# A change to a kernel

A Trainium2 kernel in raw Bass. Each change is traced through the code before it is run; then its result is given, and at the end why.

## The inputs

From the reference program:

~~~python
D_MODEL = 1024
BATCH = 1
SEQ = 512
DEPTH = 1
N_FOURIER_GROUPS = 4
FOURIER_GROUP_DIM = 128
FOURIER_WIDTH = N_FOURIER_GROUPS * FOURIER_GROUP_DIM
DIL_PATTERNS = ((128, 1), (512, 4), (2048, 16))
N_DIL_GROUPS = 3
HEADS_PER_DIL_GROUP = 4
DIL_HEAD_DIM = 64
DIL_HEADS = N_DIL_GROUPS * HEADS_PER_DIL_GROUP
DIL_WIDTH = DIL_HEADS * DIL_HEAD_DIM
DIL_OUT_WIDTH = HEADS_PER_DIL_GROUP * DIL_HEAD_DIM
MEM_LEN = 256
MEM_HEADS = 4
MEM_HEAD_DIM = 128
MEM_WIDTH = MEM_HEADS * MEM_HEAD_DIM
N_BRANCHES = 3
COL_A_END = FOURIER_WIDTH
COL_B_END = COL_A_END + 3 * DIL_WIDTH
COL_C_END = COL_B_END + MEM_WIDTH
COL_TOTAL = COL_C_END + N_BRANCHES * D_MODEL
REL_BUCKETS = 32
REL_MAX_DIST = 1024
PEER_HEADS = 8
PEER_KEYS = 128
PEER_EXPERTS = PEER_KEYS * PEER_KEYS
PEER_QUERY_DIM = 128
PEER_HALF = PEER_QUERY_DIM // 2
PEER_TOPK = 16
PEER_CHUNK = 128
ALPHA = (2.0 * DEPTH) ** 0.25
BETA = (8.0 * DEPTH) ** -0.25
LN_EPS = 1e-5
NEG_INF = -1e30
_drawn_inputs = setup_inputs
def setup_inputs(seed: int = 0) -> dict:
    key = jax.random.key(seed)
    ks = jax.random.split(key, 24)
    f32 = jnp.float32
    def nrm(k, shape, scale):
        return jax.random.normal(k, shape, f32) * scale
    return {
        "x": nrm(ks[0], (BATCH, SEQ, D_MODEL), 1.0),
        "mem": nrm(ks[1], (BATCH, MEM_LEN, D_MODEL), 1.0),
        "rel_bias": nrm(ks[2], (REL_BUCKETS, DIL_HEADS), 0.5),
        "ln0_g": 1.0 + nrm(ks[3], (D_MODEL,), 0.02),
        "ln0_b": nrm(ks[4], (D_MODEL,), 0.02),
        "w_in": nrm(ks[5], (DEPTH, D_MODEL, COL_TOTAL), D_MODEL ** -0.5),
        "b_in": nrm(ks[6], (DEPTH, COL_TOTAL), 0.02),
        "w_a": nrm(ks[7], (DEPTH, FOURIER_WIDTH, D_MODEL), FOURIER_WIDTH ** -0.5),
        "w_b": nrm(ks[8], (DEPTH, DIL_OUT_WIDTH, D_MODEL), DIL_OUT_WIDTH ** -0.5),
        "w_c": nrm(ks[9], (DEPTH, MEM_WIDTH, D_MODEL), MEM_WIDTH ** -0.5),
        "w_mem_kv": nrm(ks[10], (DEPTH, D_MODEL, 2 * MEM_WIDTH), D_MODEL ** -0.5),
        "w_o": nrm(ks[11], (DEPTH, D_MODEL, D_MODEL), BETA * D_MODEL ** -0.5),
        "ln1_g": 1.0 + nrm(ks[12], (DEPTH, D_MODEL), 0.02),
        "ln1_b": nrm(ks[13], (DEPTH, D_MODEL), 0.02),
        "w_pq": nrm(ks[14], (DEPTH, D_MODEL, PEER_HEADS * PEER_QUERY_DIM), D_MODEL ** -0.5),
        "sub_keys1": nrm(ks[15], (DEPTH, PEER_KEYS, PEER_HALF), PEER_HALF ** -0.5),
        "sub_keys2": nrm(ks[16], (DEPTH, PEER_KEYS, PEER_HALF), PEER_HALF ** -0.5),
        "u_tab": nrm(ks[17], (DEPTH, PEER_EXPERTS, D_MODEL), D_MODEL ** -0.5),
        "v_tab": nrm(ks[18], (DEPTH, PEER_EXPERTS, D_MODEL), BETA),
        "ln2_g": 1.0 + nrm(ks[19], (DEPTH, D_MODEL), 0.02),
        "ln2_b": nrm(ks[20], (DEPTH, D_MODEL), 0.02),
    }
def setup_inputs(seed=0):
    import zlib
    import numpy as np
    out = dict(_drawn_inputs(seed))
    spreads = {}
    factors = {'b_in': 3.191, 'ln2_g': 2.836, 'ln2_b': 2.949}
    for name, (base, spread) in spreads.items():
        noise = np.random.default_rng([zlib.crc32(name.encode()), seed]).standard_normal(out[name].shape)
        drawn = base * np.exp(spread * noise) if base else spread * noise
        out[name] = __import__('jax').numpy.asarray(drawn.astype(out[name].dtype))
    for name, factor in factors.items():
        out[name] = (out[name] * factor).astype(out[name].dtype)
    return out
~~~

## The kernel

This version passes the check below. Parts that the changes do not touch are left out, as marked.

~~~python
from contextlib import ExitStack
import math
import numpy as np
import concourse.bass as bass
from concourse import mybir
F32 = mybir.dt.float32
F32R = mybir.dt.float32r
F16 = mybir.dt.float16
U32 = mybir.dt.uint32
I32 = mybir.dt.int32
ALU = mybir.AluOpType
ACT = mybir.ActivationFunctionType
AX = mybir.AxisListType
P = 128
# ... lines 15 to 18 left out
GT = 2
GW = GT * P
DK = D // P
# ... lines 22 to 26 left out
BUCKETS = 32
# ... lines 28 to 40 left out
KEYS = 128
# ... lines 42 to 47 left out
GN = len(GATHER) * HEADS
STEPS = DN + GN
ROWS = 5
TAB_RING = 3
KEY_ROWS = KEYS
CHUNKS = 2
CW = KEYS // CHUNKS
BT = 8
BI = 4
BATCHES = GW // BT
# ... lines 58 to 62 left out
YO_PAIRS, TAIL_PAIRS = 44, 48
TOP_PAIRS = 8
NORM_PAIRS = 6
REST_PAIRS = 30
TOP_LATE, TOP_SOON, LATEST = 46, 53, 116
X_PAIRS = (22, 0)
V_PAIRS = (100, PAIRS_IN - TAIL_PAIRS - NORM_PAIRS - TOP_PAIRS - REST_PAIRS - sum(X_PAIRS) - 100)
SUM_FROM = TAIL_PAIRS + NORM_PAIRS + TOP_PAIRS + REST_PAIRS - LAG
SUMMED = range(SUM_FROM, SUM_FROM + X_PAIRS[0])
# ... lines 72 to 77 stand in the diff
YO_UNITS = 24
HELD, EXP_AT = 48, 40
ZA, QK, VV, QC, GA = range(0, 2), range(2, 8), range(8, 11), range(11, 13), range(13, 25)
SPLIT = list(QK) + list(QC)
PAIRS = TILES * DIL_HEADS
BRANCH_ORDER = [(2 * jj + i, b) for jj in range(DK // 2) for b in range(3) for i in range(2)]
BRANCH_AT = {key: n for n, key in enumerate(BRANCH_ORDER)}
SIGS = 4
# ... lines 86 to 93 left out
def x_pairs(c, b):
    return chunk_pairs(c) + X_PAIRS[c] * b // BATCHES
def v_pairs(c, i):
    return x_pairs(c, BATCHES) + V_PAIRS[c] * i // CW
def by_vector(n):
    return n - max(0, min(n, SUMMED.stop) - SUMMED.start)
class Units:
    def __init__(self):
        self.index, self.bank, self.reader, self.ordinal, self.before = {}, {}, {}, {}, {}
# ... lines 103 to 105 left out
    def add(self, key, reader, bank=None, width=1):
        if bank is None:
            bank, self.turn = self.turn, (self.turn + 1) % BANKS
        self.before[key] = {self.owner[b] for b in range(bank, bank + width)} - {None}
        for b in range(bank, bank + width):
            self.owner[b] = key
        self.index[key], self.bank[key], self.reader[key] = len(self.index), bank, reader
        self.emptied[reader] += 1
        self.ordinal[key] = self.emptied[reader]
# ... lines 115 to 126 left out
def query_units(g):
    out = [(("h1T", tile, q), "act") for tile in GROUPS[g] for q in range(2)]
    for n in range(HEADS):
        out.append((("Q", g, n), "act"))
        if n >= 1:
            out += score_units(g, n - 1)
    return out + score_units(g, HEADS - 1)
def tail_units():
    first, second = gate_units(0), gate_units(1)
    return (first + out_units(0) + second[:EARLY_NEXT] + query_units(0) + second[EARLY_NEXT:] + out_units(1)
            + query_units(1))
def dense_units():
    out = []
    for e in range(CW):
# ... lines 141 to 152 stand in the diff
    for m in range(2):
        for q in range(2):
            u.add(("memT", m, q), "act")
    for n in range(4):
        u.add(("kT", n), "act")
    for c in range(2):
        for m in range(2):
            u.add(("vm", c, m), "act")
# ... lines 161 to 178 left out
    u.add(("S0", 0), "act", bank=0, width=2)
# ... lines 180 to 184 left out
    for i in range(PAIRS + 1):
        if i + 1 < PAIRS:
            u.add(("S0", i + 1), "act", bank=2 * ((i + 1) % 2), width=2)
        if i == PAIRS:
            for n, (key, reader) in enumerate(tail[:EARLY_GATES]):
                u.add(key, reader, bank=n)
        if i >= 1:
            u.add(("O", i - 1), "dve", bank=6 + i % 2)
        if i < PAIRS:
            u.add(("T0", i), "act", bank=4)
            u.add(("T1", i), "dve", bank=5)
    u.turn = EARLY_GATES
    for key, reader in tail[EARLY_GATES:]:
# ... lines 198 to 206 stand in the diff
def chunk_of(key):
    what, g = key[0:2]
    if what == "h1T":
        return None
    if what == "G":
        return "in", GA[0] + 4 * key[3] + key[2] // 2, g
    if what == "Yo":
        return "abc"[key[3]], key[2] // 2, g
# ... lines 215 to 217 left out
def chunk_plan():
    c = []
    for n in range(4):
        c.append((("kv", n), ("kT", 2 * n + 1) if n < 2 else ("vm", n - 2, 1)))
    for n in list(ZA) + list(QK):
        c.append((("in", n), ("z", 2 * n + 1)))
    for n in QC:
        c.append((("in", n), ("z", 2 * n + 1)))
    for n in VV:
        c.append((("in", n), ("v", n - VV[0], TILES - 1)))
    final = {}
    for key, _ in tail_units():
# ... lines 230 to 234 left out
    for i, (key, last) in enumerate(c):
        slot = i % RING if i < late else (i - late) % LATE_RING
        loads[slot] = loads.get(slot, 0) + 1
        out.append((key, last, slot, held.get(slot), 16 * loads[slot]))
        held[slot] = last
    return out, late
def build(nc, x, mem, rel_bias, ln0_g, ln0_b, w_in, b_in, w_a, w_b, w_c, w_mem_kv, w_o,
# ... lines 242 to 245 left out
    gates_kept = nc.dram_tensor("gates_kept", [CW // GRP, P, GW // KEPT, GRP * KEPT], F32).ap()
    h_kept = nc.dram_tensor("h_kept", [P, GT * D], F32).ap()
# ... lines 248 to 252 left out
    with ctx:
# ... lines 254 to 267 left out
        def at(kb, size):
            return arena[:, kb * K:(kb + size) * K]
        h = at(0, 16).rearrange("p (r d) -> p r d", r=TILES)
        hT = at(16, 16).rearrange("p (k s) -> p k s", k=DK)
        gains = at(32, 8).rearrange("p (a d) -> p a d", a=2)
        slot01 = at(40, 16).rearrange("p (s k n) -> p s k n", s=2, k=DK)
        o_0 = at(56, 5).rearrange("p (k s) -> p k s", k=10)
        merged = at(66, 12).rearrange("p (k s) -> p k s", k=DK)
        sig = at(78, 6).rearrange("p (b s) -> p b s", b=SIGS)
        part = at(84, 3).rearrange("p (b s) -> p b s", b=2)
        qT = at(61, 3).rearrange("p (b s) -> p b s", b=2)
        scores = [at(170, 16).rearrange("p (s k) -> p s k", s=GN), at(88, 16).rearrange("p (s k) -> p s k", s=DN)]
        u_ring = at(104, 4 * ROWS).rearrange("p (j d) -> p j d", j=ROWS)
        v_ring = at(124, 4 * ROWS).rearrange("p (j d) -> p j d", j=ROWS)
        ut_ring = at(144, 4 * TAB_RING).rearrange("p (j k e) -> p j k e", j=TAB_RING, k=DK)
# ... lines 283 to 288 stand in the diff
        hotg = [t.rearrange("p (g i e t) -> p g i e t", g=BT // BI, i=2, t=BI)
                for t in (vt_ring[:, TAB_RING - 1, :].bitcast(F16), hotg_1[:])]
        kept = at(170, 8).rearrange("p (j e t) -> p j e t", j=2, t=KEPT)
        gates_back = [t.rearrange("p (q e t) -> p q e t", e=GRP, t=KEPT) for t in (at(8, 8), at(170, 8))]
        slot23 = at(162, 16).rearrange("p (s k n) -> p s k n", s=2, k=DK)
        o_1 = at(146, 15).rearrange("p (k s) -> p k s", k=10)
        zT = at(106, 32).rearrange("p (t s) -> p t s", t=16)
        kT = at(138, 4).rearrange("p (t s) -> p t s", t=4)
        vm = at(142, 4).rearrange("p (m n) -> p m n", m=2)
        v_sb = at(94, 12).rearrange("p (r n) -> p r n", r=TILES)
        B0 = DIL_HEADS * TABLES * P
        bias = arena[:, 66 * K:66 * K + B0].rearrange("p (h j m) -> p h j m", h=DIL_HEADS, j=TABLES)
        prob = at(84, 8).rearrange("p (b k) -> p b k", b=2)
        probT = at(178, 8).rearrange("p (b j q) -> p b j q", b=2, j=8)
        zaT = at(66, 8).rearrange("p (g s) -> p g s", g=4)
        pq = at(74, 16).rearrange("p (r g c) -> p r g c", r=TILES, g=4)
# ... lines 305 to 309 left out
        mask = hT[0:DIL_HEADS, 0:5, :].rearrange("p a b -> p (a b)")[:, 0:TABLES * DELTAS]
        beta = at(56, 10)[0:DIL_HEADS, 0:TABLES * DELTAS]
        o = [o_0, o_1]
        h_back = u_ring[:, 0:GT, :]
        iota_w = at(182, 2).bitcast(U32).rearrange("p (e t) -> p e t", t=BI)
# ... lines 315 to 321 left out
        stats = sb("stats", [P, GT, 2, 6])
# ... lines 323 to 334 left out
        iota_x = sb("iota_x", [P, KEYS, BI], F16)
# ... lines 336 to 342 left out
        keyT = sb("keyT", [P, GW // BI, 2, BI], F16)
        gateT = at(168, 2).bitcast(F16)[:, 0:2 * GW].rearrange("p (g i t) -> p g i t", i=2, t=BI)
        scaled = early[:, 256:512].rearrange("p (i t) -> p i t", i=2)
        diag = at(169, 1).rearrange("p (j n) -> p j n", j=2)
        ps = ctx.enter_context(nc.psum_tensor("ps", [P, BANKS, 512], F32))
        summed_ps = ps[:, 0:2, :].rearrange("p a (b c) -> p (a b) c", c=P)
        y_ps = ps[:, 2:6, :].rearrange("p (r a) b -> p r (a b)", r=GT)
# ... lines 350 to 364 left out
        ut_landed = [sem(f"ut_landed{j}") for j in range(TAB_RING)]
        vt_landed = [sem(f"vt_landed{j}") for j in range(TAB_RING)]
        vt_used = sem("vt_used")
# ... lines 368 to 371 left out
        coef_ready, diag_ready, v_summed, drained = sem("coef_ready"), sem("diag_ready"), sem("v_summed"), sem("drained")
        spilled, gates_out = sem("spilled"), [sem(f"gates_out{j}") for j in range(2)]
        gates_landed, regated = [sem(f"gates_landed{j}") for j in range(2)], sem("regated")
        h_out, h_in, h_scaled = sem("h_out"), sem("h_in"), sem("h_scaled")
        out_ready, out_stored = sem("out_ready"), sem("out_stored")
        def bank(key, lo=0, hi=512):
            return ps[:, units.bank[key], lo:hi]
# ... lines 379 to 383 left out
        def wait_done(eng, key):
            eng.wait_ge(emptied[units.reader[key]], units.ordinal[key])
        def tokens(g):
            return slice(GROUPS[g][0] * P, GROUPS[g][0] * P + WIDTHS[g])
        def attended_of(r):
            return o[0] if r == 0 else o[1][:, :, (r - 1) * P:r * P]
        def query(g, n):
            return qT[:, (g * HEADS + n) % 2, 0:WIDTHS[g]]
        def score_of(s):
            g, i = divmod(s, DN)
            return scores[g][:, i, :]
        def landed_at(n):
            return 16 * (n // ROWS + 1)
        def split_chunk(n):
            slot = chunk_at["in", n][2]
            m = SPLIT.index(n)
            high = w_high[m % 2 if n in QK else m - len(QK) + 2]
            return high, slot01[:, slot] if slot < 2 else slot23[:, slot - 2], w_low[slot]
        def quads(ap):
            return ap.rearrange("p (a b) -> p a b", a=4)
        block = ctx.enter_context(nc.Block())
        @block.sync
        def _(sp):
# ... lines 407 to 442 left out
            def u_table(e):
                if e >= TAB_RING:
                    wait_full(sp, ("S", e - TAB_RING))
                sp.dma_start(ut_ring[:, e % TAB_RING], u_cols[e]).then_inc(ut_landed[e % TAB_RING], 16)
            def v_table(e):
                if e >= TAB_RING:
                    sp.wait_ge(vt_used, e - TAB_RING + 1)
                sp.dma_start(vt_ring[:, e % TAB_RING, :], v_tab[0, e * KEYS:(e + 1) * KEYS, :]
                             ).then_inc(vt_landed[e % TAB_RING], 16)
            for e in range(TAB_RING):
                u_table(e)
            sp.wait_ge(h1_ready, TILES)
            sp.dma_start(h_kept.rearrange("p (r d) -> p r d", r=GT), h[:, GT:TILES, :]).then_inc(h_out, 16)
            sp.dma_start(gains[:, 0, :], row(ln2_g[0])).then_inc(ln2_in, 16)
            sp.dma_start(gains[:, 1, :], row(ln2_b[0])).then_inc(ln2_in, 16)
            wait_full(sp, ("Q", 1, HEADS - 1))
            for e in range(TAB_RING - 1):
                v_table(e)
            for e in range(TAB_RING, CW + TAB_RING):
                u_table(e)
            for q in range(GW // KEPT):
# ... lines 464 to 469 stand in the diff
                if j >= 2:
                    sp.wait_ge(regated, j - 1)
                sp.dma_start(gates_back[j % 2].rearrange("p q e t -> p q (e t)"), gates_kept[j]).then_inc(gates_landed[j % 2], 16)
            for j in range(2):
# ... lines 474 to 481 stand in the diff
                    gates_in(e // GRP)
            sp.wait_ge(u_used, GN * TOPK)
            sp.wait_ge(h_out, 16)
            sp.dma_start(h_back, h_kept.rearrange("p (r d) -> p r d", r=GT)).then_inc(h_in, 16)
            for n, t in enumerate(GATHER):
                sp.wait_ge(out_ready, n + 1)
                sp.dma_start(out_rows[t], h[:, t, :]).then_inc(out_stored, 16)
            for n, t in enumerate(DENSE):
                sp.wait_ge(out_ready, GT + n + 1)
# ... lines 491 to 493 left out
        def _(pool):
# ... lines 495 to 497 left out
            nc.gpsimd.iota(iota_w, [[1, KEYS], [0, BI]], base=0, channel_multiplier=0).then_inc(consts, 1)
# ... lines 499 to 547 left out
        def _(pe):
# ... lines 549 to 555 left out
            def mm(dst, lhsT, rhs, start, stop):
                return nc.tensor.matmul(dst, lhsT, rhs, start=start, stop=stop, skip_group_check=True)
            def product(key, dst, pairs):
                begin(key)
                for n, (lhsT, rhs) in enumerate(pairs):
                    last = mm(dst, lhsT, rhs, n == 0, n == len(pairs) - 1)
                last.then_inc(full, 1)
            def transposes(key, srcs):
                begin(key)
                for n, src in enumerate(srcs):
                    last = nc.tensor.transpose(bank(key, n * P, (n + 1) * P), src, ident[:])
                last.then_inc(full, 1)
# ... lines 568 to 598 left out
            def project(n):
                w = chunk(("in", n // 2))
                product(("z", n), bank(("z", n)),
                        [(w[:, k, (n % 2) * P:(n % 2 + 1) * P], hT[:, k, :]) for k in range(DK)])
# ... lines 603 to 606 left out
            for r in range(TILES):
                for gg in range(2):
                    key = ("PQ", r, gg)
                    begin(key)
                    for g in range(2):
                        last = mm(bank(key, g * 256, (g + 1) * 256), zaT[:, 2 * gg + g, r * P:(r + 1) * P], chan,
                                  True, True)
                    last.then_inc(full, 1)
            wait_done(pe, ("PQ", TILES - 1, 1))
            pe.wait_ge(fourier_in, 32)
            for g in range(4):
                key = ("Y", g)
                begin(key)
                for lo, table, part_of in ((0, cos_t, pq[:, :, g, 0:P]), (EVEN, sin_t, pq[:, :, g, P:2 * P])):
                    for r in range(TILES):
                        last = mm(bank(key, lo, lo + table.shape[2]), part_of[:, r, :], table[:, r, :],
                                  r == 0, r == TILES - 1)
                last.then_inc(full, 1)
# ... lines 625 to 636 left out
            def raw_scores(i):
# ... lines 638 to 642 left out
                mm(two_banks(key, 768, 1024), zT[:, 12 + hd, toks], kT[:, hd, :], True, True)
                mm(two_banks(key, 0, 512), zT[rows, hd // 2, toks], zT[rows, 6 + hd // 2, :], True, True)
                for g in (1, 2):
                    last = mm(two_banks(key, 384 + 128 * g, 512 + 128 * g), zT[rows, 2 * g + hd // 2, toks],
                              zT[rows, 6 + 2 * g + hd // 2, toks], True, True)
                last.then_inc(full, 1)
            def attended(i):
# ... lines 650 to 654 left out
                for j in range(6):
                    tile, g = (j, 0) if j < 4 else (r, j - 3)
                    col = g * 256 + (hd // 2) * P
                    mm(bank(key, 0, P), v_sb[:, tile, col:col + P], probT[:, i % 2, j, :], j == 0, j == 5)
                for m in range(2):
                    last = mm(bank(key, P, 2 * P), vm[:, m, hd * P:(hd + 1) * P], probT[:, i % 2, 6 + m, :],
                              m == 0, m == 1)
                last.then_inc(full, 1)
            def tail_unit(key):
                what, g = key[0:2]
                if what == "G":
                    j, b = key[2:]
                    w = chunk(chunk_of(key))
                    product(key, bank(key, 0, WIDTHS[g]), [(w[:, k, (j % 2) * P:(j % 2 + 1) * P], hT[:, k, tokens(g)])
# ... lines 669 to 686 left out
                elif what == "Q":
# ... lines 688 to 691 left out
                    product(key, bank(key, 0, WIDTHS[g]), [(w[:, k, (n % 2) * P:(n % 2 + 1) * P], hT[:, k, tokens(g)])
                                                           for k in range(DK)])
                elif what == "SC":
                    n, half = key[2:]
                    wait_done(pe, ("Q", g, n))
                    begin(key)
                    for i, tile in enumerate(score_tiles(g)[half]):
                        r = tile - GROUPS[g][0]
                        last = mm(bank(key, i * 2 * KEYS, (i + 1) * 2 * KEYS), query(g, n)[:, r * P:(r + 1) * P],
                                  KK[:], True, True)
                    last.then_inc(full, 1)
# ... lines 703 to 710 left out
            for c in range(3):
                w = chunk(("in", VV[0] + c))
                for r in range(TILES):
                    product(("v", c, r), bank(("v", c, r), 0, CHUNK),
                            [(hT[:, k, r * P:(r + 1) * P], w[:, k, :]) for k in range(DK)])
# ... lines 716 to 730 left out
            for key, _ in tail[EARLY_GATES:]:
                tail_unit(key)
            def table_dots(e):
                key = ("S", e)
                pe.wait_ge(ut_landed[e % TAB_RING], 16 * (e // TAB_RING + 1))
                product(key, bank(key, 0, GW), [(ut_ring[:, e % TAB_RING, k, :], hT[:, k, GW:2 * GW]) for k in range(DK)])
            def scatter(b):
# ... lines 738 to 745 stand in the diff
                        last = mm(into, hots[:, b % 2, t // BI, 1, :, t % BI], hotg[b % 2][:, t // BI, i, :, t % BI],
                                  i == 0, i == 1)
                last.then_inc(full, 1)
            def weigh(n):
                j = n - SUMMED.start
                if j == 0:
                    for e in range(CW - 2, CW):
                        wait_done(pe, ("S", e))
                pe.wait_ge(v_landed[n % ROWS], landed_at(n))
                pe.wait_ge(diag_ready, j + 1)
                for half in range(2):
# ... lines 757 to 762 stand in the diff
                    pe.wait_ge(spilled, BATCHES)
                if e >= CW and e % GRP == 0:
                    pe.wait_ge(regated, (e - CW) // GRP + 1)
# ... lines 766 to 773 stand in the diff
                table_dots(e)
                if e == CW - 4:
                    for r in range(GT):
                        tail_unit(("ET", r))
# ... lines 778 to 793 stand in the diff
            def take(key, dst, src, func=ACT.Copy, **kw):
                wait_full(sca, key)
                nc.scalar.activation(dst, src, func, **kw).then_inc(done, 1)
            for m in range(2):
                for q in range(2):
                    take(("memT", m, q), memT[:, 4 * q:4 * q + 4, m * P:(m + 1) * P], quads(bank(("memT", m, q))))
            for n in range(4):
                take(("kT", n), kT[:, n, :], bank(("kT", n), 0, MEM))
            for c in range(2):
                for m in range(2):
                    take(("vm", c, m), vm[:, m, c * CHUNK:(c + 1) * CHUNK], bank(("vm", c, m), 0, CHUNK))
            take(("bT",), bT[:], bank(("bT",), 0, 50))
            wait_done(sca, ("bT",))
            wait_done(sca, ("beta", 5))
            for r in range(TILES):
                for q in range(2):
                    take(("h0T", r, q), hT[:, 4 * q:4 * q + 4, r * P:(r + 1) * P], quads(bank(("h0T", r, q))))
            for n in range(4):
                take(("z", n), zaT[:, n, :], bank(("z", n)), ACT.Identity, bias=bT[:, n:n + 1])
            for n in list(range(4, 16)) + list(range(22, 26)):
                place = n - 4 if n < 16 else n - 10
                take(("z", n), zT[:, place, :], bank(("z", n)), ACT.Identity, bias=bT[:, n:n + 1])
            def exps(i):
                sca.wait_ge(nm_ready, i + 1)
                if i >= 2:
                    wait_full(sca, ("T1", i - 2))
# ... lines 820 to 825 left out
            for i in range(PAIRS):
                if i + 1 < PAIRS:
                    exps(i + 1)
                if i >= 2:
                    wait_full(sca, ("O", i - 2))
                take(("T0", i), probT[:, i % 2, 0:4, :], quads(bank(("T0", i))))
            def tail_unit(key):
                what, g = key[0:2]
                if what == "G":
                    j, b = key[2:]
                    at_n = BRANCH_AT[j, b]
                    if at_n >= SIGS or g >= 1:
                        wait_done(sca, ("Yo", g - (at_n < SIGS)) + BRANCH_ORDER[at_n - SIGS])
                    n = 2 * GA[0] + 8 * b + j
                    take(key, sig[:, at_n % SIGS, 0:WIDTHS[g]], bank(key, 0, WIDTHS[g]), ACT.Sigmoid, bias=bT[:, n:n + 1])
                elif what == "h1T":
                    tile, q = key[1:]
                    take(key, hT[:, 4 * q:4 * q + 4, tile * P:(tile + 1) * P], quads(bank(key)))
                elif what == "Q":
                    n = key[2]
                    if n >= 2:
                        wait_full(sca, score_units(g, n - 2)[-1][0])
                    elif g >= 1:
                        wait_full(sca, score_units(g - 1, HEADS - 2 + n)[-1][0])
                    take(key, query(g, n), bank(key, 0, WIDTHS[g]))
                elif what == "SC":
                    n, half = key[2:]
                    if g == 1 and half == 0:
                        take(key, scores[1].rearrange("p (r n) k -> p r n k", r=GT)[:, :, n, :],
                             bank(key).rearrange("p (r k) -> p r k", r=GT))
                    else:
                        take(key, scores[0][:, g * HEADS + n, :], bank(key, 0, 2 * KEYS))
            def gates_of(s):
                sca.wait_ge(best_ready, s + 1)
                nc.scalar.activation(gate[:, s, :], best[:, s, :], ACT.Exp, bias=neg_max[:, s:s + 1],
                                     accum_out=gate_sum[:, s:s + 1]).then_inc(gate_ready, 1)
            def activate(s):
                sca.wait_ge(u_used, (s + 1) * TOPK)
                nc.scalar.activation(act[:, s % 2, :], dots[:, s % 2, :], ACT.Gelu).then_inc(act_ready, 1)
            def after_pairs(lo, hi):
                for p in range(lo, hi):
                    s, k = divmod(p, TOPK)
                    if k == TOPK - 1 and s < GN:
                        activate(s)
# ... lines 870 to 875 stand in the diff
            def diagonal(n):
                j, (s, k) = n - SUMMED.start, divmod(n, TOPK)
                sca.wait_ge(coef_ready, s + 1)
                if j >= 2:
                    sca.wait_ge(v_summed, j - 1)
                nc.scalar.activation(diag[:, j % 2, :], ident[:], ACT.Copy, scale=coef[:, s % 2, k:k + 1]
                                     ).then_inc(diag_ready, 1)
            def spill(b):
                key, (q, i) = ("X", b), divmod(b, KEPT // BT)
                wait_done(sca, key)
                if q >= 2:
                    sca.wait_ge(gates_out[q % 2], 16 * (q // 2))
                bk = units.bank[key]
                nc.scalar.activation(kept[:, q % 2, :, i * BT:(i + 1) * BT].rearrange("p e (k t) -> p k e t", k=2),
                                     ps[:, bk:bk + 2, 4 * CW:8 * CW].rearrange("p k (e t) -> p k e t", t=4),
                                     ACT.Copy).then_inc(spilled, 1)
            tail, n = tail_units(), 0
            for key, reader in tail:
                if reader == "act":
# ... lines 895 to 904 left out
            rest_pairs = lambda e: top_pairs(CW) + REST_PAIRS * max(0, e - 34) // (CW - 34)
            for e in range(CW):
                if e == EXP_AT:
                    sca.wait_ge(logits_ready, 1)
                    nc.scalar.activation(gate[:, GN:STEPS, :], gate[:, GN:STEPS, :], ACT.Exp).then_inc(exps_ready, 1)
                table_acts(e)
                after_pairs(top_pairs(e), top_pairs(e + 1))
                after_pairs(rest_pairs(e), rest_pairs(e + 1))
# ... lines 913 to 925 stand in the diff
            nc.scalar.activation(h_back, h_back, ACT.Copy, scale=ALPHA).then_inc(h_scaled, 1)
        @block.vector
        def _(dve):
            done = emptied["dve"]
            class Chain:
                def __init__(self, base):
                    self.base, self.n = base, 0
                def value(self):
                    return self.base + self.n
                def add(self, *ins):
                    for x in ins:
                        x.then_inc(dve_step, 1)
                        self.n += 1
# ... lines 939 to 944 left out
            def layer_norm(x, tiles, c, landed, value, ready):
                n = len(tiles)
                at_n = slice(tiles[0], tiles[0] + n)
                for m in range(0, n, GT):
                    for i, r in enumerate(tiles[m:m + GT]):
# ... lines 950 to 952 left out
                    c.link(*[nc.vector.bn_aggr(moments[:, r, :], stats[:, i, :, :].rearrange("p a b -> p (a b)"))
                             for i, r in enumerate(tiles[m:m + GT])])
# ... lines 955 to 957 left out
                c.link(nc.vector.tensor_scalar(rs[:, 2, at_n].bitcast(I32), rs[:, 1, at_n].bitcast(I32), -1.0,
                                               RSQRT_GUESS, ALU.mult, ALU.add))
                for _ in range(3):
                    c.link(nc.vector.tensor_tensor(rs[:, 3, at_n], rs[:, 2, at_n], rs[:, 2, at_n], ALU.mult))
                    c.link(nc.vector.tensor_tensor(rs[:, 3, at_n], rs[:, 3, at_n], rs[:, 0, at_n], ALU.mult))
                    c.link(nc.vector.tensor_scalar(rs[:, 4, at_n], rs[:, 3, at_n], -0.5, 1.5, ALU.mult, ALU.add))
                    c.link(nc.vector.tensor_tensor(rs[:, 2, at_n], rs[:, 2, at_n], rs[:, 4, at_n], ALU.mult))
                dve.wait_ge(landed, value)
                for r in tiles:
                    c.link(nc.vector.scalar_tensor_tensor(
                        out=x(r), in0=x(r), scalar=moments[:, r, 0:1], in1=gains[:, 0, :], op0=ALU.subtract,
                        op1=ALU.mult))
                    nc.vector.scalar_tensor_tensor(
                        out=x(r), in0=x(r), scalar=rs[:, 2, r:r + 1], in1=gains[:, 1, :], op0=ALU.mult,
# ... lines 972 to 980 left out
            for b in range(6):
# ... lines 982 to 984 left out
                nc.vector.scalar_tensor_tensor(out=beta[:, lo:hi], in0=bank(key, 0, hi - lo)[0:DIL_HEADS],
                                               scalar=1.0 / SCALE_B, in1=mask[:, lo:hi], op0=ALU.mult,
# ... lines 987 to 1000 left out
            for i in range(2):
                split(hT[:, 4 * i:4 * i + 4, :], hT_high[i], hT_low[:, 4 * i:4 * i + 4, :])
# ... lines 1003 to 1009 left out
            half = P // 2
            for g in range(4):
# ... lines 1012 to 1016 left out
                for at, n, r, to in ((0, P, 1, 0), (P, half, 2, 0), (P + half, half - 1, 0, 1)):
                    even, odd = bank(key, at, at + n), sines[:, at:at + n]
# ... lines 1019 to 1021 left out
                nc.vector.tensor_copy(tile_of(0)[:, 0:P:half], bank(key, ODD, EVEN)).then_inc(done, 1)
# ... lines 1023 to 1027 left out
            def maxima(i):
# ... lines 1029 to 1039 left out
                c.link(nc.vector.tensor_reduce(mx[:, i % 2, 1:2], two_banks(key, 768, 1024), AX.X, ALU.max))
                nc.vector.tensor_scalar(nm[:, i % 2, 0:1], mx[:, i % 2, 0:1], mx[:, i % 2, 2:3], -SCALE_B,
                                        ALU.max, ALU.mult)
                nc.vector.tensor_scalar(nm[:, i % 2, 1:2], mx[:, i % 2, 1:2], -SCALE_C, None, ALU.mult
                                        ).then_inc(nm_ready, 1)
            def normalise(i):
# ... lines 1046 to 1048 left out
                nc.vector.tensor_scalar(prob[:, i % 2, 0:768], prob[:, i % 2, 0:768], rinv[:, i % 2, 0:1], None,
                                        ALU.mult)
                nc.vector.tensor_scalar(prob[:, i % 2, 768:1024], prob[:, i % 2, 768:1024], rinv[:, i % 2, 1:2],
                                        None, ALU.mult).then_inc(prob_ready, 1)
# ... lines 1053 to 1082 left out
            def tail_unit(key):
                what, g = key[0:2]
                wait_full(dve, key)
                if what == "Yo":
# ... lines 1087 to 1089 left out
                    into, gated = merged[:, j, 0:m], part[:, n % 2, 0:m]
                    if b == 0:
                        nc.vector.tensor_tensor(into, sig[:, n % SIGS, 0:m], bank(key, 0, m), ALU.mult
                                                ).then_inc(done, 1)
                    else:
                        c.link(nc.vector.tensor_tensor(gated, sig[:, n % SIGS, 0:m], bank(key, 0, m), ALU.mult))
                        wait_done(dve, ("Yo", g, j, b - 1))
                        nc.vector.tensor_tensor(into, into, gated, ALU.add).then_inc(done, 1)
                elif what == "WO":
# ... lines 1099 to 1101 left out
                    nc.vector.scalar_tensor_tensor(out=h[:, tile, cols], in0=h[:, tile, cols], scalar=ALPHA,
                                                   in1=bank(key, 0, CHUNK), op0=ALU.mult, op1=ALU.add
                                                   ).then_inc(done, 1)
                elif what == "ET":
# ... lines 1106 to 1110 left out
                    c.link(nc.vector.tensor_scalar(scaled[:, r, :], bank(key, 2 * P, 3 * P), GATE_UP, None, ALU.mult))
# ... lines 1112 to 1117 left out
            def top_halves(s):
# ... lines 1119 to 1122 left out
                half = lambda t, x: t[:, x * KEYS:(x + 1) * KEYS]
                for r in range(2):
                    lo, hi = 8 * r, 8 * r + 8
                    src = score_of(s) if r == 0 else s12b
                    c.link(*[nc.vector.max(v12[:, x, lo:hi], half(src, x)) for x in range(2)])
                    c.add(*[nc.vector.max_index(i12[:, x, lo:hi], v12[:, x, lo:hi], half(src, x)) for x in range(2)])
                    if r == 0:
                        c.add(*[nc.vector.match_replace(half(s12b, x), v12[:, x, lo:hi], half(src, x), LOWEST)
                                for x in range(2)])
                    c.wait()
            def top_pairs(s):
# ... lines 1134 to 1144 left out
                if s < GN:
                    nc.vector.tensor_scalar(neg_max[:, s:s + 1], best[:, s, 0:1], -1.0, None, ALU.mult
# ... lines 1147 to 1153 left out
                c.link(nc.vector.tensor_tensor(
                    pick, pick, i12[:].unsqueeze(2).broadcast_to([P, 2, TOPK, TOPK]), ALU.mult))
                if s >= GN:
                    c.add(nc.vector.tensor_reduce(keys_of[:, :, s - GN, :], pick, AX.X, ALU.add))
                else:
                    c.link(nc.vector.tensor_reduce(e12[:], pick, AX.X, ALU.add))
                    nc.vector.scalar_tensor_tensor(out=experts[:, s, :], in0=e12[:, 0, :], scalar=float(KEYS),
                                                   in1=e12[:, 1, :], op0=ALU.mult, op1=ALU.add
                                                   ).then_inc(expert_ready, 1)
            def logits():
                mine = slice(GN, STEPS)
                c.wait()
                nc.vector.tensor_tensor(gate[:, mine, :], best[:, mine, :],
                                        best[:, mine, 0:1].broadcast_to([P, DN, TOPK]), ALU.subtract
                                        ).then_inc(logits_ready, 1)
            def shares():
                mine = slice(GN, STEPS)
                dve.wait_ge(exps_ready, 1)
                c.link(nc.vector.tensor_reduce(gate_sum[:, mine], gate[:, mine, :], AX.X, ALU.add))
                c.link(nc.vector.reciprocal(gate_inv[:, mine], gate_sum[:, mine]))
                nc.vector.tensor_tensor(gate[:, mine, :], gate[:, mine, :],
                                        gate_inv[:, mine].unsqueeze(2).broadcast_to([P, DN, TOPK]), ALU.mult
                                        ).then_inc(shares_ready, 1)
            def one_hots(b):
                if b >= 2:
                    wait_full(dve, ("X", b - 2))
                elif b == 0:
                    wait_done(dve, ("ET", GT - 1))
                    dve.wait_ge(h_out, 16)
                fours = slice(b * BT // BI, (b + 1) * BT // BI)
                n = BT // BI * 2
                wide = lambda t: t[:, fours].rearrange("p g x t -> p (g x) t").unsqueeze(2).broadcast_to([P, n, KEYS, BI])
                c.link(nc.vector.tensor_tensor(
                    hots[:, b % 2].rearrange("p g x e t -> p (g x) e t"),
                    iota_x[:].unsqueeze(1).broadcast_to([P, n, KEYS, BI]), wide(keyT), ALU.is_equal))
                for g in range(BT // BI):
                    last = nc.vector.tensor_tensor(
                        hotg[b % 2][:, g], hots[:, b % 2, g, 0].unsqueeze(1).broadcast_to([P, 2, KEYS, BI]),
                        gateT[:, b * BT // BI + g].unsqueeze(2).broadcast_to([P, 2, KEYS, BI]), ALU.mult)
                last.then_inc(hot_ready, 1)
            def dot(s, k):
# ... lines 1195 to 1199 left out
                nc.vector.tensor_tensor_reduce(row, row, h[:, GATHER[s // HEADS], :], 1.0, 0.0, ALU.mult, ALU.add,
                                               dots[:, s % 2, k:k + 1]).then_inc(u_used, 1)
            def coefficient(s):
# ... lines 1203 to 1208 left out
                nc.vector.scalar_tensor_tensor(
                    out=coef[:, s % 2, :], in0=gate[:, s, :], scalar=gate_inv[:, s:s + 1],
                    in1=act[:, s % 2, :], op0=ALU.mult, op1=ALU.mult).then_inc(coef_ready, 1)
                dve.wait_ge(coef_ready, s + 1)
            def weigh(s, k):
# ... lines 1214 to 1217 left out
                if n % (HEADS * TOPK) == 0:
                    nc.vector.tensor_scalar(y_acc, row, by, None, ALU.mult).then_inc(v_used, 1)
                else:
                    dve.wait_ge(v_used, by_vector(n))
                    nc.vector.scalar_tensor_tensor(out=y_acc, in0=row, scalar=by, in1=y_acc, op0=ALU.mult,
                                                   op1=ALU.add).then_inc(v_used, 1)
            def gathered_norm(i):
# ... lines 1225 to 1227 left out
                c.link(nc.vector.scalar_tensor_tensor(out=parts_of, in0=parts_of, scalar=ALPHA, in1=y_acc,
                                                      op0=ALU.mult, op1=ALU.add))
# ... lines 1230 to 1248 left out
            def take_spread(b):
                key = ("X", b)
                wait_full(dve, key)
                if b == 0:
                    wait_done(dve, ("S", CW - 1))
                mine = acts[:, :, b * BT:(b + 1) * BT].rearrange("p e (k t) -> p k e t", k=2)
                bk = units.bank[key]
                nc.vector.tensor_tensor(mine, ps[:, bk:bk + 2, 0:4 * CW].rearrange("p k (e t) -> p k e t", t=4),
                                        mine, ALU.mult).then_inc(done, 1)
# ... lines 1258 to 1265 stand in the diff
            first_norm(0)
            for n, key in enumerate([key for key in dve_tail if key[1] == 1]):
                tail_unit(key)
                if FIRST_TOPS - 4 < n <= FIRST_TOPS:
                    half = n - (FIRST_TOPS - 3)
                    (top_pairs if half % 2 else top_halves)(half // 2)
                pairs(tail_pairs(n - 1) if n else 0, tail_pairs(n))
            first_norm(1)
            at = TAIL_PAIRS + NORM_PAIRS
            pairs(TAIL_PAIRS, at)
            for i in range(DN):
                top_halves(GN + i)
                top_pairs(GN + i)
                pairs(at + TOP_PAIRS * i // DN, at + TOP_PAIRS * (i + 1) // DN)
            logits()
            at += TOP_PAIRS
            pairs(at, chunk_pairs(0))
            shares()
            for r in range(GT):
                tail_unit(("ET", r))
            one_hots(0)
            for b in range(BATCHES):
                if b + 1 < BATCHES:
# ... lines 1289 to 1293 left out
            nc.vector.tensor_tensor(y_acc, y_acc, summed_ps, ALU.add).then_inc(drained, 1)
            dve.wait_ge(drained, 1)
            for i in range(CW + GATED_LAG):
                if i < CW:
                    pairs(v_pairs(0, i), v_pairs(0, i + 1))
                if i >= GRP - 1 + GATED_LAG and (i - GATED_LAG) % GRP == GRP - 1:
                    regate((i - GATED_LAG) // GRP)
            pairs(v_pairs(1, 0), v_pairs(1, CW))
            gathered_norm(1)
            dve.wait_ge(vt_used, KEYS)
            dve.wait_ge(h_scaled, 1)
            for r in range(GT):
                c.link(nc.vector.scalar_tensor_tensor(out=h_back[:, r, :], in0=y_ps[:, r, :], scalar=1.0 / GATE_UP,
                                                      in1=h_back[:, r, :], op0=ALU.mult, op1=ALU.add))
            layer_norm(lambda r: h_back[:, r - GT, :], list(DENSE), c, ln2_in, 32, out_ready)
def t5_bucket(rel):
    half, exact = BUCKETS // 2, BUCKETS // 4
    n = np.abs(rel)
    nf = np.maximum(n, 1).astype(np.float32)
    large = exact + (np.log(nf / exact) / np.float32(math.log(1024 / exact)) * (half - exact)).astype(np.int32)
    return np.where(rel > 0, half, 0) + np.where(n < exact, n, np.minimum(large, half - 1))
# ... lines 1315 to 1345 left out
def kernel(**inputs):
# ... lines 1347 to 1353 left out
    u_cols = _np.ascontiguousarray(given["u_tab"].reshape(KEYS, KEYS, DK, P).transpose(0, 3, 2, 1))
# ... lines 1355 to 1361 left out
~~~

## The check

Each version is built for the chip and then run in the instruction-level simulator with its race detector on. The run must end, and the outputs must be finite and agree with the reference within bounds. A version can fail by a data race, a semaphore race, a deadlock, NaN or inf, wrong values, a read of memory that it has not written, or a refusal by the build. The simulator fills memory that was never written with NaN and refuses most reads of bytes that still belong to an earlier tile.

## Change 1, to the kernel above

~~~diff
--- before.py
+++ after.py
@@ -72,6 +72,8 @@
 KEPT = 2 * BT
 GRP = 8
 GATED_LAG = 4
+AHEAD = 4
+AHEAD_AT = {BATCHES // 8 + k * BATCHES // AHEAD: k for k in range(AHEAD)}
 FIRST_TOPS = 6
 TOP_PAIR = {TOPK * (s - 2) + TOP_AT: s for s in range(2, GN)}
 TOP_PAIR = {TOP_LATE if s == 4 else TOP_SOON if s == 5 else TOPK * 5 if s == 7 else LATEST if s == 8 else p: s for p, s in TOP_PAIR.items()}
@@ -141,12 +143,14 @@
         out.append((("S", e), "act"))
         if e == CW - 4:
             out += [(("ET", r), "dve") for r in range(GT)]
-    out += [(("X", b), "dve") for b in range(BATCHES)]
-    for c in range(CHUNKS):
-        for i in range(CW):
-            out.append((("V", c * CW + i), None))
-            if c + 1 < CHUNKS:
-                out.append((("S", (c + 1) * CW + i), "act"))
+    for b in range(BATCHES):
+        out.append((("X", b), "dve"))
+        if b in AHEAD_AT:
+            out.append((("S", CW + AHEAD_AT[b]), "act"))
+    for e in range(KEYS):
+        out.append((("V", e), None))
+        if CW + AHEAD + e < KEYS:
+            out.append((("S", CW + AHEAD + e), "act"))
     return out
 def plan():
     u = Units()
@@ -198,9 +202,9 @@
         u.add(key, reader)
     for key, reader in dense_units():
         if key[0] == "S":
-            u.add(key, reader, bank=key[1] % 2)
+            u.add(key, reader, bank=key[1] % 2 + (6 if CW <= key[1] < CW + AHEAD else 0))
         elif key[0] == "X":
-            u.add(key, reader, bank=2 + 2 * (key[1] % 3), width=2)
+            u.add(key, reader, bank=2 + 2 * (key[1] % 2), width=2)
         elif key[0] == "ET":
             u.add(key, reader, bank=6 + key[1])
     return u
@@ -283,6 +287,7 @@
         vt_ring = at(156, 4 * TAB_RING).rearrange("p (j d) -> p j d", j=TAB_RING)
         acts = at(40, 64).rearrange("p (e t) -> p e t", e=CW)
         y_acc = hT[:, :, 0:P]
+        ahead = hT[:, :, P:2 * P].rearrange("p (e r) t -> p e r t", e=AHEAD)
         onehots = arena[:, 8 * K:16 * K].bitcast(F16)
         hots = onehots.rearrange("p (b g x e t) -> p b g x e t", b=2, g=BT // BI, x=2, t=BI)
         hotg_1 = sb("hotg_1", [P, 2 * KEYS * BT], F16)
@@ -464,6 +469,9 @@
                 sp.wait_ge(spilled, (q + 1) * KEPT // BT)
                 sp.dma_start(gates_kept[:, :, q, :].rearrange("j p n -> p j n"),
                              kept[:, q % 2].rearrange("p (j e) t -> p j (e t)", e=GRP)).then_inc(gates_out[q % 2], 16)
+                for b in range(q * KEPT // BT, (q + 1) * KEPT // BT):
+                    if b in AHEAD_AT:
+                        u_table(CW + AHEAD_AT[b] + TAB_RING)
             wait_full(sp, ("X", BATCHES - 1))
             v_table(TAB_RING - 1)
             def gates_in(j):
@@ -474,8 +482,8 @@
                 sp.wait_ge(gates_out[j], 16 * (GW // KEPT // 2))
             for e in range(TAB_RING, KEYS):
                 v_table(e)
-                if CW + e < KEYS:
-                    u_table(CW + e)
+                if CW + AHEAD + e < KEYS:
+                    u_table(CW + AHEAD + e)
                 if e < 2 + TAB_RING:
                     gates_in(e - TAB_RING)
                 elif e % GRP == GRP - 1 and 2 * GRP < e < CW + 2:
@@ -738,8 +746,8 @@
                 key = ("X", b)
                 pe.wait_ge(hot_ready, b + 1)
                 begin(key)
-                if b >= 3:
-                    pe.wait_ge(spilled, b - 2)
+                if b >= 2:
+                    pe.wait_ge(spilled, b - 1)
                 for t in range(BT):
                     into = ps[:, units.bank[key] + t // BI, t % BI:BI * KEYS:BI]
                     for i in range(2):
@@ -757,6 +765,10 @@
                     last = mm(ps[:, half, :], diag[:, j % 2, :], v_ring[:, n % ROWS, half * 512:(half + 1) * 512],
                               j == 0, j == len(SUMMED) - 1)
                 last.then_inc(v_summed, 1)
+            def gated(e):
+                if CW <= e < CW + AHEAD:
+                    return ahead[:, e - CW]
+                return acts[:, e % CW, :].rearrange("p (r t) -> p r t", r=GT)
             def table_sums(e):
                 if e == 0:
                     wait_done(pe, ("X", BATCHES - 1))
@@ -766,8 +778,7 @@
                 pe.wait_ge(vt_landed[e % TAB_RING], 16 * (e // TAB_RING + 1))
                 for r in range(GT):
                     for half in range(2):
-                        last = mm(y_ps[:, r, half * 512:(half + 1) * 512],
-                                  acts[:, e % CW, r * P:(r + 1) * P],
+                        last = mm(y_ps[:, r, half * 512:(half + 1) * 512], gated(e)[:, r],
                                   vt_ring[:, e % TAB_RING, half * 512:(half + 1) * 512], e == 0, e == KEYS - 1)
                 last.then_inc(vt_used, 1)
             for e in range(CW):
@@ -778,16 +789,17 @@
             for b in range(BATCHES + 1):
                 if b < BATCHES:
                     scatter(b)
+                if b in AHEAD_AT:
+                    table_dots(CW + AHEAD_AT[b])
                 if b >= 1:
                     for p in range(x_pairs(0, b - 1), x_pairs(0, b)):
                         weigh(p - LAG)
-            for c in range(CHUNKS):
-                for i in range(CW):
-                    table_sums(c * CW + i)
-                    if c + 1 < CHUNKS:
-                        if c == 0 and i == 0:
-                            pe.wait_ge(drained, 1)
-                        table_dots((c + 1) * CW + i)
+            for e in range(KEYS):
+                table_sums(e)
+                if e == 0:
+                    pe.wait_ge(drained, 1)
+                if CW + AHEAD + e < KEYS:
+                    table_dots(CW + AHEAD + e)
         @block.scalar
         def _(sca):
             done = emptied["act"]
@@ -870,6 +882,10 @@
                     if p in TOP_PAIR:
                         gates_of(TOP_PAIR[p])
             def table_acts(e):
+                if CW <= e < CW + AHEAD:
+                    take(("S", e), ahead[:, e - CW],
+                         bank(("S", e), 0, GW).rearrange("p (r t) -> p r t", r=GT), ACT.Gelu)
+                    return
                 if e >= CW:
                     sca.wait_ge(vt_used, e - CW + 1)
                 take(("S", e), acts[:, e % CW, :], bank(("S", e), 0, GW), ACT.Gelu)
@@ -913,13 +929,15 @@
             after_pairs(rest_pairs(CW), chunk_pairs(0))
             for b in range(BATCHES):
                 spill(b)
+                if b in AHEAD_AT:
+                    table_acts(CW + AHEAD_AT[b])
                 after_pairs(x_pairs(0, b), x_pairs(0, b + 1))
                 for p in range(x_pairs(0, b), x_pairs(0, b + 1)):
                     diagonal(p - LAG)
             for c in range(CHUNKS):
                 for i in range(CW):
-                    if c + 1 < CHUNKS:
-                        table_acts((c + 1) * CW + i)
+                    if c + 1 < CHUNKS and CW + AHEAD + i < KEYS:
+                        table_acts(CW + AHEAD + i)
                     after_pairs(v_pairs(c, max(0, i - ACT_LAG)), v_pairs(c, max(0, i + 1 - ACT_LAG)))
                 after_pairs(v_pairs(c, CW - ACT_LAG), v_pairs(c, CW))
             sca.wait_ge(h_in, 16)
@@ -1258,8 +1276,14 @@
             def regate(j):
                 wait_done(dve, ("S", CW + (j + 1) * GRP - 1))
                 dve.wait_ge(gates_landed[j % 2], 16 * (j // 2 + 1))
-                mine = acts[:, j * GRP:(j + 1) * GRP, :].rearrange("p e (q t) -> p q e t", t=KEPT)
-                nc.vector.tensor_tensor(mine, mine, gates_back[j % 2], ALU.mult).then_inc(regated, 1)
+                n = AHEAD if j == 0 else 0
+                if j == 0:
+                    for r in range(GT):
+                        mine = ahead[:, :, r].rearrange("p e (q t) -> p q e t", t=KEPT)
+                        nc.vector.tensor_tensor(mine, mine, gates_back[0][:, r * P // KEPT:(r + 1) * P // KEPT, 0:AHEAD],
+                                                ALU.mult)
+                mine = acts[:, j * GRP + n:(j + 1) * GRP, :].rearrange("p e (q t) -> p q e t", t=KEPT)
+                nc.vector.tensor_tensor(mine, mine, gates_back[j % 2][:, :, n:GRP], ALU.mult).then_inc(regated, 1)
             dve_tail = [key for key, reader in tail_units() if reader == "dve"]
             for key in [key for key in dve_tail if key[1] == 0]:
                 tail_unit(key)
~~~

### Trace

1. Hunks in order.
 - Constants: AHEAD = 4. With BT = 8 and GW = 256, BATCHES = 32, so AHEAD_AT = {4: 0, 12: 1, 20: 2, 28: 3}.
 - `dense_units`: S64 to S67 go among the X units; the later order is V0, S68, V1, S69 and so on.
 - `plan`: S64 to S67 take banks 6 and 7; X takes banks 2 to 5 in two pairs instead of three; other S units keep bank `key[1] % 2`.
 - Memory: `ahead` is tokens 128 to 255 of `hT`.
 - `sync`: u_table 67 to 70 move into the `kept` loop, and later loads shift by four.
 - `scatter`: the `spilled` wait becomes b - 1 from b = 2.
 - `gated` and `table_sums`: the stationary operand comes from `ahead` for e = 64 to 67.
 - PE main loops: four early `table_dots`; afterwards dots(68 + e) follow sums(e).
 - ACT: `table_acts` branches for 64 to 67; the loops shift by four.
 - `regate`: group 0 is split between `ahead` and `acts`.

2. Shapes of `ahead`. `hT` is [P, 8, 512], the slice is [P, 8, 128], and `(e r)` with e = 4 gives [P, 4, 2, 128]. `ahead[:, e - CW]` is [P, 2, 128], and the source `bank(("S", e), 0, GW)` split with r = GT has the same shape. `gated(e)[:, r]` is [P, 128] on both branches, as the old `acts[:, e % CW, r * P:(r + 1) * P]` was. ScalarE reading PSUM and writing SBUF is legal by the access tables.

3. Does anything still use tokens 128 to 255 of `hT`? `table_dots` reads `hT[:, k, GW:2 * GW]`, tokens 256 to 511, and `y_acc` is tokens 0 to 127. The Q products that read tile 1 stand earlier on the PE queue than S64, and the ACT write follows `wait_full(sca, key)` for S64. The Trainium skill's tensor-engine page says that matmuls start and complete in program order, so those reads are over. Aliases in the omitted memory lines cannot be checked.

4. X with two bank pairs. X0 is in 2-3, X1 in 4-5 and X2 in 2-3 again. Scatter(2) needs X0 spilled: `pe.wait_ge(spilled, b - 1)` asks for 1, and spill(0) is the first increment. Scatter(31) asks for 30, which spill(29) supplies. `spill` itself begins with `wait_done(sca, key)`, so a spill also implies that the vector read is done. This closes on the new count.

5. Early dots. S64 and S66 use bank 6; S65 and S67 use bank 7. S66 is issued at b = 20, after S64 at b = 4. ACT runs `table_acts(64)` after spill(4), with no `vt_used` wait because the branch returns first. Nothing there needs a later PE instruction: spill(4) needs X4 alone, and scatter(4) precedes dots(64) on PE.

6. U loads. The loop `range(TAB_RING, CW + TAB_RING)` loads up to 66. At q = 2, b = 4 gives u_table(67), which waits for S64 full; SP has already waited for `spilled` 6, and scatter(5) follows dots(64). At q = 14, b = 28 loads 70, which waits for S67. The main loop begins at e = 3 with u_table(71). The sequence has no gap.

7. The shifted main loop on PE. `for e in range(KEYS): table_sums(e)`, then `table_dots(CW + AHEAD + e)`. The first trips are sums(0), dots(68), sums(1), dots(69), sums(2), dots(70), sums(3), dots(71), sums(4). Banks: S68 is not below CW + AHEAD = 68, so it has offset 0 and bank 0; S69 has bank 1; S70 bank 0; S71 bank 1. Can ACT empty bank 0 before dots(70)?

8. `table_acts(68)` does not take the new branch. It reaches the unchanged `if e >= CW: sca.wait_ge(vt_used, e - CW + 1)`, which asks for 5. The destination is `acts[:, 68 % 64]` = slot 4, which sums(4) must read first, so the count 5 is the right one for that slot. `vt_used` rises by one per `table_sums`, in `last.then_inc(vt_used, 1)`.

9. dots(70) runs `product`, which calls `begin(key)`. The body of `begin` is omitted, but `Units.add` records `self.before[key]` as the owners of the bank, here S68, the only unit in bank 0 since S66 went to bank 6. `begin` is the only call there that could wait for the previous owner's reader. So PE at dots(70) waits for ACT to empty S68.

10. Values at that point: sums(0), sums(1) and sums(2) are issued, so `vt_used` reaches at most 3. ACT needs 5 for S68. The fourth and fifth increments come from sums(3) and sums(4), behind dots(70) on the PE queue. PE waits for ACT, and ACT waits for PE. Does any other source raise `vt_used`? The printed code has only `table_sums`; the vector's weighted sums raise `v_used`.

11. Contrast with the version before: dots(64 + i) followed sums(i), and ACT wanted i + 1, which had just been issued. The lead of four was added to dots, but only 64 to 67 got separate storage. From 68 on, a result must stay in its bank until sums four trips later, and two banks hold only two such results.

12. Remaining places. `regate(0)` reads `gates_back[0][:, ..., 0:AHEAD]` per r, matching [P, 8, 4, 16] on both sides. It waits for S71, which itself lies behind the cycle. SP's u_table(73) would wait for S70 and stall too. The `drained` wait still precedes dots(68), the first write to bank 0 after the summed values. None of these breaks the cycle.

13. Weighing: the early phase (steps 3 to 6) shows no printed fault before the main loop. The cycle of PE at dots(70) with ACT at S68 is fixed by queue order and does not depend on timing. If `begin` did not wait, bank 0 would be overwritten instead, but the recorded owners point to a wait. The forecast is a deadlock at the third trip of the sums loop.

Verdict before the run: it deadlocks (chance of passing: 3 in 100).

### Result

The version deadlocked.

~~~text
DeadlockException: Deadlock detected!
simulate(): machine quiescent with 40 timeline(s) still parked — deadlock:
  Core 0: ACT waits for PE, PE waits for ACT.
  Core 0: ACT is stuck at I-8703 (EventSemaphore, just before kernel.py:808): vt_used (Sem145) is 3 and must be >= 5. PE I-6735 (Matmult, kernel.py:565) would add 1, but comes 11 instructions after I-6723, where PE is stuck; 124 more instructions would add to it.
~~~

## Trying a fix

Steps 7 to 11 found it: ACT is stuck at `vt_used` 3 wanting 5, for S68 in slot 4, while PE waits at dots(70). Units from 68 need slots freed four sums earlier: slot e - 68, with the wait, `gated` and `regate` moved alike.

~~~diff
--- before.py
+++ after.py
@@ -98,4 +98,6 @@
 def v_pairs(c, i):
     return x_pairs(c, BATCHES) + V_PAIRS[c] * i // CW
+def act_slot(e):
+    return e if e < CW else e - CW - AHEAD
 def by_vector(n):
     return n - max(0, min(n, SUMMED.stop) - SUMMED.start)
@@ -769,5 +771,5 @@
                 if CW <= e < CW + AHEAD:
                     return ahead[:, e - CW]
-                return acts[:, e % CW, :].rearrange("p (r t) -> p r t", r=GT)
+                return acts[:, act_slot(e), :].rearrange("p (r t) -> p r t", r=GT)
             def table_sums(e):
                 if e == 0:
@@ -888,6 +890,6 @@
                     return
                 if e >= CW:
-                    sca.wait_ge(vt_used, e - CW + 1)
-                take(("S", e), acts[:, e % CW, :], bank(("S", e), 0, GW), ACT.Gelu)
+                    sca.wait_ge(vt_used, act_slot(e) + 1)
+                take(("S", e), acts[:, act_slot(e), :], bank(("S", e), 0, GW), ACT.Gelu)
             def diagonal(n):
                 j, (s, k) = n - SUMMED.start, divmod(n, TOPK)
@@ -1283,5 +1285,5 @@
                         nc.vector.tensor_tensor(mine, mine, gates_back[0][:, r * P // KEPT:(r + 1) * P // KEPT, 0:AHEAD],
                                                 ALU.mult)
-                mine = acts[:, j * GRP + n:(j + 1) * GRP, :].rearrange("p e (q t) -> p q e t", t=KEPT)
+                mine = acts[:, j * GRP + n - AHEAD:(j + 1) * GRP - AHEAD, :].rearrange("p e (q t) -> p q e t", t=KEPT)
                 nc.vector.tensor_tensor(mine, mine, gates_back[j % 2][:, :, n:GRP], ALU.mult).then_inc(regated, 1)
             dve_tail = [key for key, reader in tail_units() if reader == "dve"]
~~~

ACT's S68 now asks for `vt_used` 1 and writes slot 0, which sums(0) has read, so dots(70) after sums(2) can proceed; the pattern holds through S127 in slot 59. `regate` covers slots 0 to 3, then 8j - 4 to 8j + 3, matching the gates of each group. The remaining risk is a race hidden behind the deadlock, in the split multiply of group 0 or an omitted alias of `hT`. Chance of passing: 88 in 100.

The patched version passed the check.

The run confirms that the early phase, the new slots and the split `regate` pass together; no hunk was tested alone, and the patched version was not run on a chip. The patch cures the fault: the smaller count matches a slot whose last reader has run. It gives up neither the four early units nor the lead of four, and leaves slots 60 to 63 unused after their first sums. The printed code shows no other place to mend.

## Why change 1 failed

The deciding rule, from the code and the message, is that a wait cannot be met by an increment queued behind an instruction that depends on that wait. Before the change the sum that freed a slot stood directly ahead of the dots that refilled it, which protected these lines. A chip would hang too: the Trainium skill's hang page names unsatisfiable semaphore waits as a cause.

The trace in hindsight. The forecast was right, and steps 8 to 10 decided it. The message supports step 9 and eases step 13's doubt about `begin`: PE does wait for ACT, though the message does not name the wait.

Step 5 is false where it says "spill(4) needs X4 alone". For b = 4, q is 2, so `spill` also waits for `gates_out[0]` to reach 16. The store for q = 0 supplies that after two spills, so the early phase still proceeds.

Step 9 rested on the left-out body of `begin`; step 3 left the omitted aliases open, and the patched version passed without a change to them.

To carry over. When a producer is moved further ahead of its consumer, recompute for each result which consumer trip frees its destination, and check that the PSUM banks can hold every result waiting until that trip.
